# A change to a kernel

A Trainium2 kernel in raw Bass. Each change is traced through the code before it is run; then its result is given, and at the end why.

## The inputs

From the reference program:

~~~python
D_MODEL = 1024
BATCH = 1
SEQ = 1024
DEPTH = 1
DEC_BATCH = 8
DEC_SEQ = 4
PAST_LEN = 8192
PAGE_SIZE = 128
N_BRANCH = 4
BRANCH_W = D_MODEL // 2
CONV_A_W = 3
A_GROUPS = 8
RET_HEADS = 4
RET_DK = BRANCH_W // RET_HEADS
RET_DV = BRANCH_W // RET_HEADS
ROPE_BASE = 10000.0
CONV_C_W = 31
C_GROUPS = 8
ML_HEADS = 4
ML_DK = BRANCH_W // ML_HEADS
CHUNK = 128
EPS = 1e-6
N_IN = 16 * BRANCH_W + 2 * ML_HEADS + N_BRANCH * D_MODEL
kernel_name = "hybrid_gated_parallel_conv_retnet_conformer_mlstm_step"
_drawn_inputs = setup_inputs
def setup_inputs(seed: int = 0) -> dict:
    key = jax.random.key(seed)
    ks = jax.random.split(key, 24)
    W = BRANCH_W
    f32 = jnp.float32
    def nrm(k, shape, s):
        return jax.random.normal(k, shape, f32) * s
    return {
        "x_prompt": nrm(ks[0], (BATCH, SEQ, D_MODEL), 1.0),
        "x_sample": nrm(ks[1], (DEC_BATCH, DEC_SEQ, D_MODEL), 1.0),
        "state_conv_a": nrm(ks[2], (DEPTH, DEC_BATCH, CONV_A_W - 1, W), 1.0),
        "state_ret": nrm(ks[3], (DEPTH, DEC_BATCH, RET_HEADS, RET_DK, RET_DV), 0.1),
        "state_conv_c": nrm(ks[4], (DEPTH, DEC_BATCH, CONV_C_W - 1, W), 1.0),
        "state_mlstm_C": nrm(ks[5], (DEPTH, DEC_BATCH, ML_HEADS, ML_DK, ML_DK), 0.1),
        "state_mlstm_n": nrm(ks[6], (DEPTH, DEC_BATCH, ML_HEADS, ML_DK), 0.1),
        "state_mlstm_m": nrm(ks[7], (DEPTH, DEC_BATCH, ML_HEADS), 1.0),
        "norm_g": 1.0 + nrm(ks[8], (DEPTH, D_MODEL), 0.05),
        "w_in": nrm(ks[9], (DEPTH, D_MODEL, N_IN), D_MODEL ** -0.5),
        "conv_a_w": nrm(ks[10], (DEPTH, CONV_A_W, W), CONV_A_W ** -0.5),
        "conv_c_w": nrm(ks[11], (DEPTH, CONV_C_W, W), CONV_C_W ** -0.5),
        "conv_c_b": nrm(ks[12], (DEPTH, W), 0.02),
        "ln_c_g": 1.0 + nrm(ks[13], (DEPTH, W), 0.05),
        "ln_c_b": nrm(ks[14], (DEPTH, W), 0.02),
        "ret_gn_g": 1.0 + nrm(ks[15], (DEPTH, W), 0.05),
        "ml_gn_g": 1.0 + nrm(ks[16], (DEPTH, W), 0.05),
        "ml_gate_b": jnp.concatenate([nrm(ks[17], (DEPTH, ML_HEADS), 0.1),
                                      jnp.linspace(3.0, 6.0, ML_HEADS, dtype=f32)[None, :]
                                      + nrm(ks[18], (DEPTH, ML_HEADS), 0.1)], axis=-1),
        "w_br": nrm(ks[19], (DEPTH, N_BRANCH, W, D_MODEL), W ** -0.5),
        "w_out": nrm(ks[20], (DEPTH, D_MODEL, D_MODEL), D_MODEL ** -0.5),
        "final_g": 1.0 + nrm(ks[21], (D_MODEL,), 0.05),
    }
def setup_inputs(seed=0):
    import zlib
    import numpy as np
    out = dict(_drawn_inputs(seed))
    spreads = {}
    factors = {'conv_c_b': 8.0, 'ln_c_g': 5.531, 'ln_c_b': 32.543, 'ret_gn_g': 4.073, 'ml_gn_g': 3.991}
    for name, (base, spread) in spreads.items():
        noise = np.random.default_rng([zlib.crc32(name.encode()), seed]).standard_normal(out[name].shape)
        drawn = base * np.exp(spread * noise) if base else spread * noise
        out[name] = __import__('jax').numpy.asarray(drawn.astype(out[name].dtype))
    for name, factor in factors.items():
        out[name] = (out[name] * factor).astype(out[name].dtype)
    return out
~~~

## The kernel

This version passes the check below. Parts that the changes do not touch are left out, as marked.

~~~python
from contextlib import ExitStack
import concourse.bass as bass
from concourse import mybir
F32 = mybir.dt.float32
F32R = mybir.dt.float32r
ALU = mybir.AluOpType
ACT = mybir.ActivationFunctionType
P = 128
D = 1024
KD = D // P
TP, NB, TS = 1024, 8, 4
NS = NB * TS
T = TP + NS
BLK = T // 3
W = 512
HEADS = 4
CH = TP // P
EPS = 1e-6
KSCALE = float(P) ** -0.5
CW, AW = 31, 3
EXTW = TP + CW - 1 + NB * (TS + CW - 1)
CUEW = TP + AW - 1 + NB * (TS + AW - 1)
RING = 2
BANKS = 6
V_CW, V_AW, V_CB, V_LG, V_LB, V_RG, V_MG = 0, 31, 34, 35, 36, 37, 38
NV = 39
# ... lines 27 to 31 left out
def make_plan():
    units, splits, plan = [], [], []
    def split_of(src, dst):
        splits.append((src, dst))
    def unit(kind, src, *info):
# ... lines 37 to 60 stand in the diff
        return ("wa", (base + h * P) // P)
    def mlstm(h):
        return [("mq", cols(5632, h), h), ("mk", cols(6144, h), h), ("mv", cols(6656, h), h), ("mo", cols(7168, h), h)]
    def ret(h):
        return [("rq", cols(2048, h), h + 4), ("rk", cols(2560, h), h + 4), ("rv", cols(3072, h), h + 4)]
    def z(hd):
        return [("z", cols(7680, hd) if hd < 4 else cols(3584, hd - 4), hd)]
    def glu(g):
# ... lines 69 to 106 stand in the diff
    extra = []
    for s in tail:
        plan.append(s)
        if s == ("next",):
# ... lines 111 to 114 left out
    order = []
# ... lines 116 to 134 left out
    units = [(k, i, where[s]) for k, i, s in units]
    return units, full, plan
UNITS, SPLITS, PLAN = make_plan()
# ... lines 138 to 143 left out
    for kind, _, _ in UNITS:
# ... lines 145 to 152 left out
    for u, (kind, _, _) in enumerate(UNITS):
# ... lines 154 to 157 left out
    return out
SGN = running(("z", "az", "cz", "cg"))
# ... lines 160 to 169 stand in the diff
def hybrid_step(nc, xT, xtok, ngain, wa, wg, wi, wb, wo, vec, fg, gbias, c1, c2, decay, rot, ah, chist, m0, st,
                y, sa_p, sa_s, sc_p, sc_s, o_p, o_s, om_p, om_s):
    ctx = ExitStack()
    with ctx:
        base = -(-nc.sbuf_base // 32) * 32
        spot = [base]
        def at(name, shape, dt, offset):
            return nc.alloc_sbuf_tensor_at(name, shape, dt, offset=offset)
# ... lines 178 to 184 left out
        def sem(name):
            return ctx.enter_context(nc.semaphore(name))
        h_hi = sb("h_hi", [P, KD, T], F32R)
        h_lo = sb("h_lo", [P, KD, T], F32R)
        acc_at = spot[0]
        acc = sb("acc", [P, KD, T])
        o_at = spot[0]
# ... lines 192 to 197 left out
        vc = sb("vc", [P, HEADS, NV])
        eps = sb("eps", [P, 1])
# ... lines 200 to 208 stand in the diff
        buf_at = [x_at, x_at + 12 * T]
        zs_at = spot[0]
        zs = sb("zs", [P, T])
        tab_at = spot[0]
        tab = sb("tab", [P, T])
        smp = sb("smp", [P, NB, P + 1])
        rt_at = spot[0]
        rt = sb("rt", [P, CH + 1, P + 1])
        sg_at = spot[0]
# ... lines 218 to 224 stand in the diff
        t1 = sb("t1", [P, P + 1])
        cn = [sb(f"cn{i}", [P, P + 1]) for i in range(2)]
        qm = sb("qm", [P, NB * (NS + TS)])
        dk = sb("dk", [P, P + NS])
        wm = sb("wm", [NS, NB])
# ... lines 230 to 268 left out
        ext = [at("ext0", [P, EXTW], F32, buf_at[0]), at("ext1", [P, EXTW], F32, buf_at[1])]
# ... lines 270 to 273 left out
        tu = at("tu", [P, BLK], F32, buf_at[0] + 5312 + 4224)
        cc = [at(f"cc{g}", [P, T], F32, zs_at + 4 * T * g) for g in range(4)]
        assert zs_at + 16 * T <= sg_at
        ta = at("ta", [P, T], F32, small_at)
        assert small_at + 4 * T <= att_end
# ... lines 279 to 285 stand in the diff
        spot[0] = o_at
        xr = [sb(f"xr{i}", [P, D]) for i in range(2)]
# ... lines 288 to 291 left out
        assert spot[0] <= o_at + 33792
        assert max(att_end, x_at + 49152) <= nc.sbuf_usable_end, (att_end, x_at)
        bank = [ctx.enter_context(nc.psum_tensor(f"bank{i}", [P, 512], F32)) for i in range(BANKS)]
# ... lines 295 to 301 stand in the diff
        lo_done = sem("lo_done")
        blk_done = sem("blk_done")
        freed = {"A": sem("freed_by_act"), "V": sem("freed_by_dve")}
        ones_set = sem("ones_set")
        sq_done = sem("sq_done")
        ss_done = sem("ss_done")
# ... lines 308 to 314 stand in the diff
        sg_ready = sem("sg_ready")
        sg_used = sem("sg_used")
        cb_used = sem("cb_used")
        gs_ready = sem("gs_ready")
        gs_used = sem("gs_used")
# ... lines 320 to 328 left out
        pb_ready = sem("pb_ready")
        t1_ready = sem("t1_ready")
# ... lines 331 to 337 stand in the diff
        var_done = sem("var_done")
        sd_done = sem("sd_done")
# ... lines 340 to 342 left out
        smp_in = sem("smp_in")
        smp_out = sem("smp_out")
        cn_final = sem("cn_final")
# ... lines 346 to 372 left out
        def tok(b):
            return slice(b * BLK, (b + 1) * BLK)
# ... lines 375 to 384 left out
        def taps_of(e, k, width):
            tail = e[:, TP + width - 1:].rearrange("p (n t) -> p n t", n=NB)
            return e[:, k:k + TP], tail[:, :, k:k + TS]
        def halves(t):
            return t[:, 0:TP], t[:, TP:T].rearrange("p (n t) -> p n t", n=NB)
# ... lines 390 to 411 left out
        class Chain:
# ... lines 413 to 416 left out
                ins.then_inc(self.s, 1)
            def wait(self):
# ... lines 419 to 439 stand in the diff
            sp.dma_start(fgb[:, :], fg.partition_broadcast(P)).then_inc(late_in, 16)
            for i in range(9):
                r0 = i * P if i < 8 else T - P
                if i >= 2:
                    sp.wait_ge(y_sum, 2 * (i - 1))
                sp.dma_start(xr[i % 2][:, :], xtok[r0:r0 + P, :]).then_inc(xr_in[i % 2], 16)
# ... lines 446 to 478 stand in the diff
                    r = P if c < CH else NS
                    mm = pe.transpose(tb[0:r, 8 * c:8 * c + 8], gif[0:8, seg(c)], ident[0:8, 0:8])
                mm.then_inc(gate_pe, 1)
            def m3():
# ... lines 483 to 486 left out
            def m4():
# ... lines 488 to 491 left out
                pe.transpose(pb[0:4, 288:320], ff[0:NS, 32:36], ident[0:NS, 0:NS]).then_inc(gate_pe, 1)
            def m5():
                pe.wait_ge(gate_dve, 5)
                pe.matmul(tb[0:1, 0:32], cm[1][:, P - 1:P], ident[0:32, 0:32], start=True, stop=True)
                pe.matmul(tb[0:1, 32:64], ft[:, P - 1:P], ident[0:32, 0:32], start=True, stop=True).then_inc(gate_pe, 1)
            def m6():
# ... lines 498 to 501 left out
                for h in range(HEADS):
                    mm = pe.matmul(tb[:, 192 + 8 * h:200 + 8 * h], ident[0:4, h:h + 1].to_broadcast([4, P]), dms[:, :],
                                   start=True, stop=True)
                mm.then_inc(gate_pe, 1)
            def m7():
                pe.wait_ge(gate_dve, 7)
                pe.transpose(pb[:, 0:32], nm[:, :], ident[0:32, 0:32])
                for i in range(3):
                    mm = pe.transpose(pb[0:NS, 32 + 4 * i:36 + 4 * i], rs[:, i, :], ident[0:4, 0:4])
                mm.then_inc(gate_pe, 1)
            def mw(c):
                t = tb if c % 2 else pb
                pe.wait_ge(gate_dve, max(8, 7 + c))
                for h in range(HEADS):
                    r = 4 * c + h
                    mm = pe.matmul(t[:, h * P:(h + 1) * P], ident[0:32, r:r + 1].to_broadcast([32, P]), nm[:, :],
                                   start=True, stop=True)
                mm.then_inc(gate_pe, 1)
            def mws():
                pe.wait_ge(gate_dve, 15)
                for h in range(HEADS):
                    mm = pe.matmul(pb[0:NS, h * NS:(h + 1) * NS], ident[0:4, h:h + 1].to_broadcast([4, NS]), rs[:, 0, :],
                                   start=True, stop=True)
                mm.then_inc(gate_pe, 1)
# ... lines 526 to 528 left out
            def a(hd, c):
# ... lines 530 to 545 left out
                pe.matmul(tb[0:r, 3 * P:3 * P + r], k[:, s], q[:, s], start=True, stop=True).then_inc(tb_ready, 1)
            def b(hd, c):
# ... lines 548 to 553 left out
                if c == 0:
                    pe.wait_ge(cn_final, 2 * hd + 1)
# ... lines 556 to 563 left out
            def bs1(hd):
                e, n = width(hd), attn(hd, CH)
                pe.wait_ge(kv_ready, n + 1)
# ... lines 567 to 573 stand in the diff
                state_half(hd, 0)
            def state_half(hd, half):
# ... lines 576 to 585 stand in the diff
                pe.wait_ge(norm_done, hd + 1)
                if half == 0:
                    pe.wait_ge(upd_done, 2 * hd + 2)
                    for g, t in ((0, tb), (1, pb)):
                        for c in range(4):
                            mm = pe.transpose(t[:, c * P:(c + 1) * P], rt[:, 4 * g + c, 0:P], ident)
                        mm.then_inc(pt_ready, 1)
                else:
                    pe.wait_ge(pt_used, 3 * hd + 1)
                    pe.transpose(tb[:, 0:NS], rt[0:NS, CH, 0:P], ident[0:NS, 0:NS]).then_inc(pt_ready, 1)
            def ln1(b):
# ... lines 597 to 600 left out
                for g in range(4):
                    mm = pe.matmul(tb[:, 0:BLK], ones[:, :], cc[g][:, tok(b)], start=(g == 0), stop=(g == 3))
                mm.then_inc(ln_pe, 1)
            def ln2(b):
                pe.wait_ge(ln_act, 2 * b + 1)
                for g in range(4):
                    mm = pe.matmul(pb[:, 0:BLK], ones[:, :], lnsq[:, g, :], start=(g == 0), stop=(g == 3))
                mm.then_inc(ln_pe, 1)
# ... lines 609 to 613 left out
            for i in range(9):
# ... lines 615 to 618 left out
                for q in range(4):
                    out = ring[2 * (i % 4) + q // 2][:, 256 * (q % 2):256 * (q % 2) + 256]
                    for k in range(KD):
                        if i == 0 and q == 2 and k == 4:
                            pe.wait_ge(lo_done, NSPL)
                        cols = slice(256 * (k % 4), 256 * (k % 4) + 256)
# ... lines 625 to 631 left out
                        mm = pe.matmul(out, h_lo[:, k, s], hi, start=False, stop=(k == KD - 1))
                    if q % 2:
                        mm.then_inc(y_pe, 1)
        @block.scalar
        def _(act):
            own = Chain(act, act_step)
            nxt = [0]
            def split_hi(n):
                src, dst = SPLITS[n]
                size = src_of(src).shape[-1]
                act.wait_ge(w_in[n % RING], 16 * (n // RING + 1))
                if dst[0] == "ring" and dst[1] >= RING:
                    act.wait_ge(blk_done, 3 * (dst[1] - RING) + 3)
                if dst[0] == "last":
                    act.wait_ge(blk_done, 3 * (NU + dst[1] - RING) + 3)
# ... lines 647 to 651 left out
                if dst == ("keep", 5):
                    act.wait_ge(acc_final, 1)
                act.activation(dst_of(dst, size)[0], stage[n % RING][:, 0:size], ACT.Copy).then_inc(hi_done, 1)
            def next_():
# ... lines 656 to 675 stand in the diff
                    act.wait_ge(sg_used, n - 1)
                act.activation(sg[n % 2][:, :], src, ACT.Sigmoid).then_inc(sg_ready, 1)
            def blk(u, b):
                kind, info, _ = UNITS[u]
                n = 3 * u + b
                ps = bank[n % BANKS][:, 0:BLK]
                if kind in ("mk", "mv", "rq", "rk", "au", "ab", "p"):
                    return
                act.wait_ge(blk_done, n + 1)
                if kind == "if":
                    if b == 0:
                        act.wait_ge(const_in, 80)
                    act.activation(gif[0:8, tok(b)], ps[0:8, :], ACT.Identity, bias=gb[:, :]).then_inc(freed["A"], 1)
                elif kind in ("mq", "mo", "rv"):
                    hd = info[0]
                    dst = {"mq": qkv[hd % 2][:, 0], "mo": ob[hd % 2][:, :], "rv": qkv[hd % 2][:, 2]}[kind]
                    act.activation(dst[:, tok(b)], ps, ACT.Copy).then_inc(freed["A"], 1)
                    if kind in ("mo", "rv") and b == 2:
                        act.wait_ge(freed["A"], FREED[n][1])
                        act.sem_inc(qkv_act, 1)
                elif kind in ("z", "az", "cz"):
                    sigmoid_to_sg(u, b, ps)
                elif kind in ("cv", "ac"):
                    m = CBN[(u, b)]
                    if m >= 3:
                        act.wait_ge(cb_used, m - 2)
                    act.activation(cb[:, tok(b)], ps, ACT.Copy).then_inc(freed["A"], 1)
                elif kind == "cg":
                    sigmoid_to_sg(u, b, ps)
                    act.wait_ge(sg_ready, SGN[(u, b)] + 1)
                    act.sem_inc(freed["A"], 1)
                elif kind == "g":
                    m = GN[(u, b)]
                    if m >= 3:
                        act.wait_ge(gs_used, m - 2)
                    if info[1] == 0:
                        act.wait_ge(olo_done, 4 * info[0] + 4)
                    act.activation(gs[info[0]][:, tok(b)], ps, ACT.Sigmoid).then_inc(freed["A"], 1)
            def m1():
                act.wait_ge(freed["A"], 3)
                act.sem_inc(gate_act, 1)
            def m2():
                act.wait_ge(gate_dve, 2)
                own(act.activation(ef[:, :], lf[:, :], ACT.Exp, scale=-1.0))
                own.wait()
                act.activation(ef[:, :], ef[:, :], ACT.Ln, bias=1.0).then_inc(gate_act, 1)
            def m7():
# ... lines 723 to 725 left out
            def mw(c):
                act.wait_ge(gate_dve, 9 + c)
                act.activation(wt[:, c, :, :], wt[:, c, :, :], ACT.Exp).then_inc(gate_act, 1)
            def mws():
                act.wait_ge(gate_dve, 17)
                act.activation(wts[:, :, :], wts[:, :, :], ACT.Exp).then_inc(gate_act, 1)
            def a(hd, c):
# ... lines 733 to 741 left out
                if c < CH:
                    own(act.activation(kw[0:r, :], tb[0:r, 0:P], ACT.Copy, scale=ws(c)[0:r]))
                if hd < 4:
                    if c == 0 and hd:
                        act.wait_ge(norm_done, hd)
# ... lines 747 to 759 stand in the diff
                inter, _, _ = head(hd)
                n, e, r = attn(hd, c), width(hd), (P if c < CH else NS)
# ... lines 762 to 764 left out
                act.activation(t1[0:r, 0:e], pb[0:r, P + 1:P + 1 + e], ACT.Copy, scale=inter(c)[0:r]).then_inc(t1_ready, 1)
            def as_(hd):
                a(hd, CH)
            def bs1(hd):
                inter, _, _ = head(hd)
                e = width(hd)
# ... lines 771 to 780 stand in the diff
            def split_out(n, src, k):
                act.wait_ge(gated, n + 1)
                act.activation(o_hi[:, k, :], src[:, :], ACT.Copy).then_inc(ohi_done, 1)
            def pt(hd, half):
                if half:
                    split_out(hd, zs, hd % 4)
            def tap0(g):
                act.wait_ge(ext_full, 3 * g + 3)
                act.wait_ge(hist_in, 16 * (g + 1))
                if g == 0:
                    act.wait_ge(olo_done, 8)
                    act.wait_ge(gs_used, 48)
                    act.wait_ge(smp_out, 16 * 8)
                for src, dst in zip(taps_of(ext[g % 2], 0, CW), halves(cc[g])):
                    act.activation(dst, src, ACT.Identity, scale=vc[:, g, V_CW:V_CW + 1],
                                   bias=vc[:, g, V_CB:V_CB + 1]).then_inc(tap0_done, 1)
            def ln1(b):
# ... lines 798 to 805 left out
            def ln2(b):
                act.wait_ge(ln_pe, 2 * b + 2)
                act.activation(lnr[:, :], pb[:, 0:BLK], ACT.Sqrt, bias=eps[:, :]).then_inc(ln_act, 1)
            def ln3(g):
                act.wait_ge(ln_dve, 6)
                if g:
# ... lines 812 to 818 stand in the diff
                    g = info[0]
                    split_out((8 if kind == "az" else 12) + g, ta if kind == "az" else cc[g], g)
            walk({"blk": blk_and_out, "next": next_, "extra": lambda i: next_(), "m1": m1, "m2": m2, "m7": m7, "mw": mw,
                  "mws": mws, "a": a, "b": b, "as": as_, "bs1": bs1, "pr": pr, "pt": pt, "tap0": tap0,
# ... lines 823 to 825 left out
            act.wait_ge(blk_done, 3 * LASTG + 3)
            act.wait_ge(freed["V"], FREED[-1][1])
            act.wait_ge(acc_final, 1)
            def fin(i):
                s = seg(i)
                act.activation(h_hi[:, :, s], acc[:, :, s], ACT.Copy).then_inc(fin_hi, 1)
            fin(0)
            fin(1)
            for i in range(9):
# ... lines 835 to 839 left out
                act.activation(junk[:, :], yt[i % 2][:, :], ACT.Square, accum_out=ss[:, i, 0:1]).then_inc(y_sq, 1)
                act.wait_ge(y_sq, i + 1)
                act.activation(ss[:, i, 1:2], ss[:, i, 0:1], ACT.Sqrt, scale=1.0 / D, bias=eps[:, :]).then_inc(y_act, 1)
# ... lines 843 to 848 left out
        def _(pool):
            nxt = [0]
            def split_lo(n):
                src, dst = SPLITS[n]
# ... lines 853 to 855 left out
                pool.tensor_tensor(lo, stage[n % RING][:, 0:size], hi.bitcast(F32), ALU.subtract).then_inc(lo_done, 1)
            def next_():
                if nxt[0] < NSPL:
                    split_lo(nxt[0])
# ... lines 860 to 868 stand in the diff
                pool.wait_ge(cn_final, 2 * hd + 2)
                pool.dma_start(o_p[hd], cn[hd % 2][:, :]).then_inc(cn_out[hd % 2], 16)
                if hd < 7:
                    pool.wait_ge(smp_out, 16 * (hd + 1))
                    pool.dma_start(smp[:, :, :], st[hd + 1]).then_inc(smp_in, 16)
            def split_out(n, src, k):
                pool.wait_ge(ohi_done, n + 1)
                pool.tensor_tensor(o_lo[:, k, :], src[:, :], o_hi[:, k, :].bitcast(F32), ALU.subtract).then_inc(olo_done, 1)
# ... lines 877 to 883 stand in the diff
                    pool.wait_ge(gate_act, 13)
                    pool.dma_start(tab[:, :], rot).then_inc(tab_in, 16)
                if kind == "z" and b == 0 and g >= 4:
                    if g > 4:
                        pool.wait_ge(sw_ready, attn(g, 0))
                    pool.dma_start(dk[:, :], decay[g - 4]).then_inc(decay_in, 16)
                if kind == "cg" and b == 2:
                    if g == 0:
                        pool.dma_start(ext[0][:, TP + CW - 1:].rearrange("p (n t) -> p n t", n=NB)[:, :, 0:CW - 1],
                                       chist[:, 0]).then_inc(hist_in, 16)
                    pool.wait_ge(ext_full, 3 * g + 3)
                    pool.wait_ge(hist_in, 16 * (g + 1))
                    e = ext[g % 2]
                    pool.dma_start(sc_p[:, g], e[:, TP:TP + CW - 1]).then_inc(ext_out[g % 2], 16)
                    pool.dma_start(sc_s[:, g], e[:, TP + CW - 1:].rearrange("p (n t) -> p n t", n=NB)[:, :, TS:]).then_inc(ext_out[g % 2], 16)
# ... lines 899 to 904 stand in the diff
                    pool.dma_start(ext[g % 2][:, TP + CW - 1:].rearrange("p (n t) -> p n t", n=NB)[:, :, 0:CW - 1],
                                   chist[:, g]).then_inc(hist_in, 16)
                if b == 2 and kind in ("az", "cz"):
                    split_out((8 if kind == "az" else 12) + g, ta if kind == "az" else cc[g], g)
                    if kind == "az" and g == 3:
                        pool.wait_ge(cao_done, 4)
                        pool.dma_start(sa_p, cao[:, :, 0:2]).then_inc(misc_out, 16)
                        pool.dma_start(sa_s, cao[:, :, 2:18]).then_inc(misc_out, 16)
            def m7():
# ... lines 914 to 924 left out
        @block.vector
# ... lines 926 to 945 stand in the diff
            own(dve.memset(ex[:, :, :], 0.0))
# ... lines 947 to 952 left out
            def rotate(ps, dst, b, n):
# ... lines 954 to 957 left out
                own(TT(dst[hw:P, :], ps[0:hw, :], s, ALU.mult))
                TT(rb[hw:P, :], ps[hw:P, :], c, ALU.mult).then_inc(freed["V"], 1)
                own.wait()
                own(TT(dst[0:hw, :], dst[0:hw, :], rb[0:hw, :], ALU.subtract))
# ... lines 962 to 968 stand in the diff
                free = lambda ins: ins.then_inc(freed["V"], 1)
                if kind in ("if", "mq", "mo", "rv", "cv", "ac", "g"):
                    return
                if kind in ("mk", "mv"):
                    hd = info[0]
                    dve.wait_ge(blk_done, n + 1)
# ... lines 975 to 981 left out
                elif kind in ("rq", "rk"):
                    hd = info[0]
                    dve.wait_ge(blk_done, n + 1)
# ... lines 985 to 988 left out
                elif kind == "z":
# ... lines 990 to 993 left out
                    TT(zs[:, tok(b)], ps, sg[m % 2][:, :], ALU.mult).then_inc(sg_used, 1)
                    dve.wait_ge(sg_used, m + 1)
# ... lines 996 to 1101 left out
            def m4():
# ... lines 1103 to 1134 left out
            def m5():
# ... lines 1136 to 1145 left out
            def m6():
# ... lines 1147 to 1154 left out
            def m7():
# ... lines 1156 to 1170 left out
            def mw(c):
# ... lines 1172 to 1179 left out
            def mws():
# ... lines 1181 to 1186 left out
            def a(hd, c):
                n, h, r = attn(hd, c), hd % 4, (P if c < CH else NS)
                if c == 0:
                    if hd >= 2:
                        dve.wait_ge(cn_out[hd % 2], 16 * (hd // 2))
                    dve.memset(cn[hd % 2][:, :], 0.0).then_inc(cn_final, 1)
                    dve.wait_ge(cn_final, 2 * hd + 1)
                    if hd == 0:
# ... lines 1195 to 1211 stand in the diff
                w_ = (wt[:, c, h, :] if c < CH else wts[:, h, :]) if hd < 4 else \
                    (dk[:, 0:P] if c < CH else dk[0:NS, P:P + NS])
# ... lines 1214 to 1219 stand in the diff
                dec = head(hd)[2](c)
                dve.wait_ge(t1_ready, n + 1)
                s = cn[hd % 2]
                if c == CH - 1:
                    dve.scalar_tensor_tensor(s[:, 0:e], s[:, 0:e], dec, pb[:, 258:258 + e], ALU.mult, ALU.add).then_inc(cn_final, 1)
# ... lines 1225 to 1228 left out
                if c == CH - 1:
                    dve.wait_ge(cn_final, 2 * hd + 2)
                dve.sem_inc(num_done, 1)
            def state_half(hd, half):
                e = width(hd)
                dve.wait_ge(upd_ready, 2 * hd + 1 + half)
                for i in range(4):
                    src = tb[:, 129 * i:129 * i + e] if i < 3 else pb[:, 258:258 + e]
# ... lines 1237 to 1241 left out
            def bs1(hd):
# ... lines 1243 to 1248 left out
            def bs2(hd):
                state_half(hd, 1)
            def pn(hd):
# ... lines 1252 to 1283 left out
            def pt(hd, half):
                gain = vc[:, hd % 4, (V_MG if hd < 4 else V_RG):(V_MG if hd < 4 else V_RG) + 1]
                parts = [(tb, slice(0, 512)), (pb, slice(512, 1024))] if half == 0 else [(tb, slice(TP, T))]
                for i, (t, s) in enumerate(parts):
                    dve.wait_ge(pt_ready, 3 * hd + 1 + i + 2 * half)
                    w_ = s.stop - s.start
                    own(dve.scalar_tensor_tensor(zs[:, s], t[:, 0:w_], gain, zs[:, s], ALU.mult, ALU.mult))
                    own.wait()
# ... lines 1292 to 1305 stand in the diff
                for g in range(4):
                    own(TT(cc[g][:, tok(b)], cc[g][:, tok(b)], tb[:, 0:BLK], ALU.subtract))
                own.wait()
                dve.sem_inc(ln_dve, 1)
            def ln2(b):
# ... lines 1311 to 1317 left out
            def ln3(g):
# ... lines 1319 to 1332 left out
            def fin(i):
                s = seg(i)
                dve.wait_ge(fin_hi, i + 1)
                TT(h_lo[:, :, s], acc[:, :, s], h_hi[:, :, s].bitcast(F32), ALU.subtract).then_inc(fin_lo, 1)
# ... lines 1337 to 1387 left out
def kernel(x_prompt, x_sample, state_conv_a, state_ret, state_conv_c, state_mlstm_C, state_mlstm_n, state_mlstm_m,
# ... lines 1389 to 1393 left out
    def arr(x):
        return np.asarray(x)
# ... lines 1396 to 1403 left out
    vec = np.concatenate([arr(conv_c_w)[0], arr(conv_a_w)[0], arr(conv_c_b), arr(ln_c_g), arr(ln_c_b), arr(ret_gn_g),
                          arr(ml_gn_g)])
    states = np.zeros((8, P, NB, P + 1), np.float32)
    states[0:4, :, :, 0:P] = arr(state_mlstm_C)[0].transpose(1, 2, 0, 3)
    states[0:4, :, :, P] = arr(state_mlstm_n)[0].transpose(1, 2, 0)
# ... lines 1409 to 1415 stand in the diff
    }
    k = _constants(np)
    ins |= {"c1": k["c1"], "c2": k["c2"], "decay": k["decay"], "rot": k["rot"]}
    ins |= {"ah": feat(arr(state_conv_a)[0]), "chist": feat(arr(state_conv_c)[0]), "m0": arr(state_mlstm_m)[0].T,
# ... lines 1420 to 1446 left out
~~~

## The check

Each version is built for the chip and then run in the instruction-level simulator with its race detector on. The run must end, and the outputs must be finite and agree with the reference within bounds. A version can fail by a data race, a semaphore race, a deadlock, NaN or inf, wrong values, a read of memory that it has not written, or a refusal by the build. The simulator fills memory that was never written with NaN and refuses most reads of bytes that still belong to an earlier tile.

## Change 1, to the kernel above

~~~diff
--- before.py
+++ after.py
@@ -37,24 +37,28 @@
         units.append((kind, info, len(splits)))
         split_of(src, ("ring", len(units) - 1))
     def phase(group, tasks):
-        tasks = list(tasks)
-        first = len(units)
+        first, at = len(units), 0
         for g in group:
             unit(*g)
         for u in range(first, len(units)):
             for b in range(3):
-                plan.append(("blk", u, b))
-                if b == 2:
-                    plan.append(("next",))
-                if tasks:
-                    for t in tasks.pop(0):
-                        plan.append(t)
-        for more in tasks:
-            plan.extend(more)
+                for half in range(2):
+                    plan.append(("blk", u, b, half))
+                    if b == 2 and half:
+                        plan.append(("next",))
+                    plan.extend(tasks.pop(at, ()))
+                    at += 1
+        for more in sorted(tasks):
+            plan.extend(tasks[more])
+    def spread(steps, start, stride):
+        out = {}
+        for i, s in enumerate(steps):
+            out.setdefault(int(start + i * stride), []).extend(s)
+        return out
     def attention(hd):
         t = [[("a", hd, 0)]]
         t += [[("b", hd, c - 1), ("a", hd, c)] for c in range(1, CH)]
-        t += [[("b", hd, CH - 1), ("as", hd)], [("bs1", hd)], [("bs2", hd), ("pn", hd)],
+        t += [[("b", hd, CH - 1), ("as", hd)], [("bs1", hd)], [("bs2", hd)], [("pn", hd)],
               [("pr", hd)], [("pt", hd, 0)], [("pt", hd, 1)]]
         return t
     def cols(base, h):
@@ -69,38 +73,38 @@
         return [("cv", cols(4096, g), g), ("cg", cols(4608, g), g)]
     def branch_a(g):
         return [("ac", cols(512, g), g), ("au", cols(1024, g), g), ("ab", cols(0, g), g), ("az", cols(1536, g), g)]
-    def project(n, order, tasks):
+    def project(n, order):
         group = []
         for j in range(KD):
             group += [("g", ("wg", n * KD + j), order, j), ("p", ("wb", n * KD + j), order, j)]
-        phase(group, tasks)
-    gates = [[], [], []] + [[("m1",)], [("m2",)], [("m3",)], [("m4",)], [("m5",)], [("m6",)], [("m7",)]]
-    gates += [[("mw", 2 * i), ("mw", 2 * i + 1)] for i in range(4)] + [[("mws",)]]
-    phase([("if", ("wi", 0))] + mlstm(0), gates)
+        return group
+    gates = [[("m1",)], [("m2",)], [("m3",)], [("m4",)], [("m5",)], [("m6",)], [("m7",)]]
+    gates += [[("mw", i)] for i in range(CH)] + [[("mws",)]]
+    phase([("if", ("wi", 0))] + mlstm(0), spread(gates, 6, 1.5))
     for h in range(1, 4):
-        phase(z(h - 1) + mlstm(h), attention(h - 1))
-    phase(z(3) + ret(0), attention(3))
-    project(3, 0, [])
+        phase(z(h - 1) + mlstm(h), spread(attention(h - 1), 0, 2))
+    p = project(3, 0)
+    phase(z(3) + ret(0) + p[:1], spread(attention(3), 0, 1.85))
+    phase(p[1:], {})
     for h in range(1, 4):
-        phase(z(h + 3) + ret(h), attention(h + 3))
-    phase(z(7) + glu(0), attention(7))
-    project(1, 1, [])
-    def taps(g, blocks):
-        per = -(-(CW - 1) // blocks)
-        out = [[("tap", g, 1 + i * per, min(CW, 1 + (i + 1) * per))] for i in range(blocks) if 1 + i * per < CW]
-        out[0].insert(0, ("tap0", g))
-        return out
+        phase(z(h + 3) + ret(h), spread(attention(h + 3), 0, 1.6))
+    p = project(1, 1)
+    phase(z(7) + glu(0) + p[:1], spread(attention(7), 0, 1.45))
+    phase(p[1:], {})
+    def taps(g):
+        return [[("tap0", g), ("tap", g, 1)]] + [[("tap", g, k)] for k in range(2, CW)]
     for g in range(1, 4):
-        phase(glu(g) + branch_a(g - 1), taps(g - 1, 16))
-    phase(branch_a(3), taps(3, 12))
-    ln = [[], []]
+        phase(glu(g) + branch_a(g - 1), spread(taps(g - 1), 0, 1.15))
+    tasks = spread(taps(3), 0, 1.3)
     for b in range(3):
-        ln += [[("ln1", b)], [], [("ln2", b)], []]
-    ln += [[("ln3", g)] for g in range(4)]
-    project(0, 2, ln)
-    phase([("cz", cols(5120, g), g) for g in range(4)], [])
+        tasks[44 + 8 * b] = [("ln1", b)]
+        tasks[48 + 8 * b] = [("ln2", b)]
+    for g in range(4):
+        tasks[72 + 4 * g] = [("ln3", g)]
+    phase(branch_a(3) + project(0, 2), tasks)
+    phase([("cz", cols(5120, g), g) for g in range(4)], {})
     body = len(plan)
-    project(2, 3, [])
+    phase(project(2, 3), {})
     cut = len(splits)
     tail, n = plan[body:], 0
     del plan[body:]
@@ -160,10 +164,6 @@
 CBN = running(("cv", "ac"))
 GN = running(("g",))
 PN = running(("p",))
-def sg_before(hd):
-    at = PLAN.index(("as", hd))
-    return sum(s[0] == "blk" and UNITS[s[1]][0] in ("z", "az", "cz", "cg") for s in PLAN[:at])
-SG_BEFORE = [sg_before(hd) for hd in range(8)]
 OSPLIT = {"M": 0, "R": 4, "A": 8, "C": 12}
 def attn(hd, c):
     return hd * (CH + 1) + c
@@ -200,9 +200,9 @@
         ng = sb("ng", [P, KD])
         ss = sb("ss", [P, 9, 2])
         x_at = spot[0]
-        xt = at("xt", [P, KD, T], F32, o_at)
-        sq = [at(f"sq{i}", [P, T], F32, acc_at + 4 * T * i) for i in range(2)]
-        rstd_b = at("rstd_b", [P, T], F32, acc_at + 8 * T)
+        xt = at("xt", [P, 3, KD, BLK], F32, o_at)
+        sq = [at(f"sq{i}", [P, KD, BLK], F32, acc_at + 4 * KD * BLK * i) for i in range(2)]
+        rstd_b = at("rstd_b", [P, T], F32, acc_at + 8 * KD * BLK)
         ones = sb("ones", [P, P])
         x_at = spot[0]
         qkv = [sb(f"qkv{i}", [P, 3, T]) for i in range(2)]
@@ -218,7 +218,8 @@
         sg = [sb(f"sg{i}", [P, BLK]) for i in range(2)]
         small_at = spot[0]
         rb = at("rb", [P, BLK], F32, sg_at)
-        kx = at("kx", [NS, 4, P], F32, sg_at)
+        v1s = at("v1s", [P, P + 1], F32, o_at + 12 * T)
+        kx = at("kx", [P, NB, P], F32, o_at + 28 * T)
         v1 = sb("v1", [P, P + 1])
         kw = sb("kw", [P, P])
         sw = sb("sw", [P, P])
@@ -279,7 +280,8 @@
         lnsq = at("lnsq", [P, 4, BLK], F32, buf_at[1])
         lnr = at("lnr", [P, BLK], F32, buf_at[0])
         sl = cb
-        gs = [zs, zs, ta, at("gs3", [P, T], F32, x_at + 40960)]
+        gs0 = at("gs0", [P, T], F32, buf_at[1])
+        gs = [gs0, gs0, ta, at("gs3", [P, T], F32, x_at + 40960)]
         tp = [None, tu, tu, at("tp3", [P, BLK], F32, x_at + 45184)]
         wx_hi = [at(f"wx_hi{i}", [P, D], F32R, x_at + 8192 * i) for i in range(6)]
         wx_lo = [at(f"wx_lo{i}", [P, D], F32R, x_at + 8192 * i + 4096) for i in range(6)]
@@ -295,7 +297,7 @@
         tb = ctx.enter_context(nc.psum_tensor("tb", [P, 512], F32))
         pb = ctx.enter_context(nc.psum_tensor("pb", [P, 512], F32))
         ident = cst[:, C_ID:C_ID + P]
-        xt_in = [sem(f"xt_in{k}") for k in range(KD)]
+        xt_in = [sem(f"xt_in{i}") for i in range(6)]
         const_in = sem("const_in")
         w_in = [sem(f"w_in{i}") for i in range(RING)]
         hi_done = sem("hi_done")
@@ -308,7 +310,8 @@
         sqrt_done = sem("sqrt_done")
         hn_done = sem("hn_done")
         hh_done = sem("hh_done")
-        hl_done = sem("hl_done")
+        hl_dve = sem("hl_dve")
+        hl_pool = sem("hl_pool")
         act_step = sem("act_step")
         dve_step = sem("dve_step")
         pool_step = sem("pool_step")
@@ -331,7 +334,6 @@
         num_done = sem("num_done")
         qkv_act = sem("qkv_act")
         qkv_dve = sem("qkv_dve")
-        kx_dve = sem("kx_dve")
         kx_ready = sem("kx_ready")
         upd_ready = sem("upd_ready")
         upd_done = sem("upd_done")
@@ -419,21 +421,22 @@
                 self.eng.wait_ge(self.s, self.n)
         @block.sync
         def _(sp):
-            for k in range(KD):
-                sp.dma_start(xt[:, k, :], xT[:, k, :]).then_inc(xt_in[k], 16)
-                if k == 1:
+            for i in range(6):
+                b, k0 = i // 2, 4 * (i % 2)
+                sp.dma_start(xt[:, b, k0:k0 + 4, :], xT[b, :, k0:k0 + 4, :]).then_inc(xt_in[i], 16)
+                if i == 1:
+                    sp.dma_start(ng[:, :], ngain).then_inc(const_in, 16)
                     sp.dma_start(cst[:, :], c1).then_inc(const_in, 16)
                     sp.dma_start(vc[:, :, :], vec).then_inc(const_in, 16)
             sp.dma_start(m0t[:, :], m0).then_inc(const_in, 16)
             sp.dma_start(gb[:, :], gbias).then_inc(const_in, 16)
-            sp.dma_start(ng[:, :], ngain).then_inc(const_in, 16)
             for n, (src, _) in enumerate(SPLITS):
                 if n >= RING:
                     sp.wait_ge(lo_done, n - RING + 1)
                 ap = src_of(src)
                 sp.dma_start(stage[n % RING][:, 0:ap.shape[-1]], ap).then_inc(w_in[n % RING], 16)
                 if n == 1:
-                    sp.wait_ge(hn_done, KD)
+                    sp.wait_ge(hn_done, 6)
                     sp.dma_start(cst2[:, :], c2).then_inc(late_in, 16)
             sp.wait_ge(blk_done, 3 * NU)
             sp.wait_ge(olo_done, 16)
@@ -446,33 +449,42 @@
         @block.tensor
         def _(pe):
             pe.wait_ge(ones_set, 1)
-            for k in range(KD):
-                pe.wait_ge(sq_done, k + 1)
-                for b in range(3):
-                    mm = pe.matmul(bank[b][:, 0:BLK], ones[:, :], sq[k % 2][:, tok(b)], start=(k == 0), stop=(k == KD - 1))
+            for b in range(3):
+                for k in range(KD):
+                    if k % 4 == 0:
+                        pe.wait_ge(sq_done, 2 * b + k // 4 + 1)
+                    mm = pe.matmul(tb[:, 0:BLK] if b == 0 else pb[:, 0:BLK] if b == 1 else bank[5][:, 0:BLK], ones[:, :],
+                                   sq[b % 2][:, k, :], start=(k == 0), stop=(k == KD - 1))
                 mm.then_inc(ss_done, 1)
-            def blk(u, b):
+            def blk(u, b, half):
                 kind, info, s = UNITS[u]
                 n = 3 * u + b
+                if half:
+                    return blk_half(u, b, 1)
                 if b == 0:
                     pe.wait_ge(lo_done, s + 1)
-                if n == 0:
-                    pe.wait_ge(hl_done, KD)
+                if u == 0:
+                    pe.wait_ge(hl_dve, b + 1)
+                    pe.wait_ge(hl_pool, b + 1)
                 if kind == "p" and b == 0 and info[1] == 0:
                     pe.wait_ge(olo_done, 4 * info[0] + 4)
                 if n >= BANKS:
                     e, c = FREED[n - BANKS]
                     pe.wait_ge(freed[e], c)
-                nk = 4 if kind == "p" else KD
+                blk_half(u, b, 0)
+            def blk_half(u, b, half):
+                kind = UNITS[u][0]
+                n, nk = 3 * u + b, (4 if kind == "p" else KD)
                 a_hi, a_lo = (o_hi, o_lo) if kind == "p" else (h_hi, h_lo)
-                for k in range(nk):
+                for k in range(nk // 2 * half, nk // 2 * (half + 1)):
                     hi = w_hi[u % RING][:, k * P:(k + 1) * P]
                     lo = w_lo[u % RING][:, k * P:(k + 1) * P]
                     out = bank[n % BANKS][:, 0:BLK]
                     pe.matmul(out, hi, a_hi[:, k, tok(b)], start=(k == 0), stop=False)
                     pe.matmul(out, hi, a_lo[:, k, tok(b)], start=False, stop=False)
                     mm = pe.matmul(out, lo, a_hi[:, k, tok(b)], start=False, stop=(k == nk - 1))
-                mm.then_inc(blk_done, 1)
+                if half:
+                    mm.then_inc(blk_done, 1)
             def m1():
                 pe.wait_ge(gate_act, 1)
                 for c in range(CH + 1):
@@ -567,7 +579,6 @@
                 pe.wait_ge(sw_ready, n + 1)
                 pe.wait_ge(num_done, n)
                 pe.wait_ge(smp_in, 16 * (hd + 1))
-                pe.wait_ge(kx_ready, 2 * hd + 1)
                 pe.matmul(pb[0:NS, 0:e], sw[0:NS, 0:NS], v1[0:NS, 0:e], start=True, stop=True)
                 for i in range(NB):
                     pe.matmul(pb[0:NS, P + 1:P + 1 + e], qm[:, NS * i:NS * i + NS], smp[:, i, 0:e], start=(i == 0), stop=(i == NB - 1))
@@ -576,10 +587,9 @@
                 e = width(hd)
                 for i in range(4):
                     out = tb[:, 129 * i:129 * i + e] if i < 3 else pb[:, 258:258 + e]
-                    mm = pe.matmul(out, kx[:, i, :], v1[0:NS, 0:e], start=True, stop=True)
+                    mm = pe.matmul(out, kx[:, 4 * half + i, :], v1s[:, 0:e], start=True, stop=True)
                 mm.then_inc(upd_ready, 1)
             def bs2(hd):
-                pe.wait_ge(kx_ready, 2 * hd + 2)
                 pe.wait_ge(upd_done, 2 * hd + 1)
                 state_half(hd, 1)
             def pt(hd, half):
@@ -656,20 +666,26 @@
                 if nxt[0] < NSPL:
                     split_hi(nxt[0])
                     nxt[0] += 1
-            for k in range(KD):
-                act.wait_ge(xt_in[k], 16)
-                if k >= 2:
-                    act.wait_ge(ss_done, k - 1)
-                act.activation(sq[k % 2][:, :], xt[:, k, :], ACT.Square).then_inc(sq_done, 1)
+            for i in range(6):
+                b, k0 = i // 2, 4 * (i % 2)
+                act.wait_ge(xt_in[i], 16)
+                if b == 2:
+                    act.wait_ge(ss_done, 1)
+                act.activation(sq[b % 2][:, k0:k0 + 4, :], xt[:, b, k0:k0 + 4, :], ACT.Square).then_inc(sq_done, 1)
+            def root(b):
+                act.wait_ge(ss_done, b + 1)
+                act.activation(rstd_b[:, tok(b)], (tb, pb, bank[5])[b][:, 0:BLK], ACT.Sqrt, scale=0.5,
+                               bias=eps[:, :]).then_inc(sqrt_done, 1)
+            act.wait_ge(ones_set, 2)
+            root(0)
             next_()
             next_()
-            act.wait_ge(ss_done, KD)
-            act.wait_ge(ones_set, 2)
             for b in range(3):
-                act.activation(rstd_b[:, tok(b)], bank[b][:, 0:BLK], ACT.Sqrt, scale=0.5, bias=eps[:, :]).then_inc(sqrt_done, 1)
-            for k in range(KD):
-                act.wait_ge(hn_done, k + 1)
-                act.activation(h_hi[:, k, :], xt[:, k, :], ACT.Copy).then_inc(hh_done, 1)
+                for i in range(2):
+                    act.wait_ge(hn_done, 2 * b + i + 1)
+                    act.activation(h_hi[:, 4 * i:4 * i + 4, tok(b)], xt[:, b, 4 * i:4 * i + 4, :], ACT.Copy).then_inc(hh_done, 1)
+                    if i == 0 and b < 2:
+                        root(b + 1)
             def sigmoid_to_sg(u, b, src):
                 n = SGN[(u, b)]
                 if n >= 2:
@@ -747,13 +763,8 @@
                     own(act.activation(so[0:r, c, :], tb[0:r, 2 * P:3 * P], ACT.Sigmoid))
                 own(act.activation(v1[0:r, 0:P], tb[0:r, P:2 * P], ACT.Copy))
                 if c == CH:
-                    act.wait_ge(kx_dve, hd + 1)
-                    act.wait_ge(sg_used, SG_BEFORE[hd])
-                    for i in range(4):
-                        own(act.activation(kx[:, i, :], tb[0:NS, 0:P], ACT.Copy, scale=wm[:, i:i + 1]))
-                    own(act.activation(kw[0:NS, :], tb[0:NS, 0:P], ACT.Copy))
-                    own.wait()
-                    act.sem_inc(kx_ready, 1)
+                    act.wait_ge(cn_final, 2 * hd + 2)
+                    own(act.activation(v1s[0:r, 0:P], tb[0:r, P:2 * P], ACT.Copy))
                 own.wait()
                 act.sem_inc(kv_ready, 1)
             def b(hd, c):
@@ -771,10 +782,6 @@
                 act.wait_ge(upd_ready, 2 * hd + 1)
                 act.wait_ge(num_done, attn(hd, CH))
                 act.activation(t1[0:NS, 0:e], pb[0:NS, P + 1:P + 1 + e], ACT.Copy, scale=inter(CH)[0:NS]).then_inc(t1_ready, 1)
-                for i in range(4):
-                    own(act.activation(kx[:, i, :], kw[0:NS, :], ACT.Copy, scale=wm[:, 4 + i:5 + i]))
-                own.wait()
-                act.sem_inc(kx_ready, 1)
             def pr(hd):
                 act.wait_ge(var_done, hd + 1)
                 act.activation(rstd[:, :], mv[:, :, 1], ACT.Sqrt, bias=eps[:, :]).then_inc(sd_done, 1)
@@ -812,7 +819,9 @@
                     act.wait_ge(ln_dve, 6 + g)
                 act.activation(sl[:, :], cc[g][:, :], ACT.Sigmoid, scale=vc[:, g, V_LG:V_LG + 1],
                                bias=vc[:, g, V_LB:V_LB + 1]).then_inc(ln_act, 1)
-            def blk_and_out(u, b):
+            def blk_and_out(u, b, half):
+                if not half:
+                    return
                 blk(u, b)
                 kind, info, _ = UNITS[u]
                 if b == 2 and kind in ("az", "cz"):
@@ -860,9 +869,13 @@
                     nxt[0] += 1
             pool.memset(ones[:, :], 1.0 / W).then_inc(ones_set, 1)
             pool.memset(eps[:, :], EPS).then_inc(ones_set, 1)
+            pool.dma_start(smp[:, :, :], st[0]).then_inc(smp_in, 16)
             next_()
             next_()
-            pool.dma_start(smp[:, :, :], st[0]).then_inc(smp_in, 16)
+            for b in range(3):
+                pool.wait_ge(hh_done, 2 * b + 1)
+                pool.tensor_tensor(h_lo[:, 0:3, tok(b)], xt[:, b, 0:3, :], h_hi[:, 0:3, tok(b)].bitcast(F32),
+                                   ALU.subtract).then_inc(hl_pool, 1)
             def upd(hd):
                 pool.wait_ge(upd_done, 2 * hd + 2)
                 pool.dma_start(o_s[hd], smp[:, :, :]).then_inc(smp_out, 16)
@@ -877,7 +890,9 @@
             def pt(hd, half):
                 if half:
                     split_out(hd, zs, hd % 4)
-            def blk(u, b):
+            def blk(u, b, half):
+                if not half:
+                    return
                 kind, info, _ = UNITS[u]
                 g = info[0] if info else 0
                 if kind == "z" and b == 0 and g == 3:
@@ -899,6 +914,7 @@
                 if kind == "cv" and b == 0 and g >= 1:
                     if g == 1:
                         pool.dma_start(ahist[:, :, :, :], ah).then_inc(ahist_in, 16)
+                        pool.wait_ge(gs_used, 48)
                     else:
                         pool.wait_ge(conv_done, g - 1)
                         pool.wait_ge(ext_out[g % 2], 32 * (g // 2))
@@ -926,20 +942,26 @@
         def _(dve):
             own = Chain(dve, dve_step)
             TT = dve.tensor_tensor
+            def lower(b):
+                dve.wait_ge(hh_done, 2 * b + 2)
+                TT(h_lo[:, 3:8, tok(b)], xt[:, b, 3:8, :], h_hi[:, 3:8, tok(b)].bitcast(F32), ALU.subtract).then_inc(hl_dve, 1)
             for b in range(3):
                 dve.wait_ge(sqrt_done, b + 1)
                 own(dve.reciprocal(rstd_b[:, tok(b)], rstd_b[:, tok(b)]))
-            own.wait()
-            for s in xt_in:
-                dve.wait_ge(s, 16)
-            dve.wait_ge(const_in, 80)
-            for k in range(KD):
-                dve.scalar_tensor_tensor(xt[:, k, :], xt[:, k, :], ng[:, k:k + 1], rstd_b[:, :], ALU.mult,
-                                         ALU.mult).then_inc(hn_done, 1)
-            for k in range(KD):
-                dve.wait_ge(hh_done, k + 1)
-                TT(h_lo[:, k, :], xt[:, k, :], h_hi[:, k, :].bitcast(F32), ALU.subtract).then_inc(hl_done, 1)
-            dve.wait_ge(hl_done, KD)
+                own.wait()
+                if b == 0:
+                    dve.wait_ge(const_in, 80)
+                dve.wait_ge(xt_in[2 * b], 16)
+                dve.wait_ge(xt_in[2 * b + 1], 16)
+                for k in range(KD):
+                    own(dve.scalar_tensor_tensor(xt[:, b, k, :], xt[:, b, k, :], ng[:, k:k + 1], rstd_b[:, tok(b)], ALU.mult,
+                                                 ALU.mult))
+                    if k % 4 == 3:
+                        own.wait()
+                        dve.sem_inc(hn_done, 1)
+                lower(b)
+            dve.wait_ge(hl_dve, 3)
+            dve.wait_ge(hl_pool, 3)
             own(dve.memset(v1[:, P:P + 1], 1.0))
             own(dve.memset(qm[:, :], 0.0))
             own(dve.memset(gg[:, :, :], 0.0))
@@ -962,7 +984,9 @@
                 dve.wait_ge(freed["V"], FREED[n][1])
                 own(TT(dst[hw:P, :], dst[hw:P, :], rb[hw:P, :], ALU.add))
                 own.wait()
-            def blk(u, b):
+            def blk(u, b, half):
+                if not half:
+                    return
                 kind, info, _ = UNITS[u]
                 n = 3 * u + b
                 ps = bank[n % BANKS][:, 0:BLK]
@@ -1195,17 +1219,20 @@
                         dve.wait_ge(gate_act, 13)
                         own(dve.memset(rt[:, :, :], 1.0))
                         own.wait()
-                    else:
+                    if hd % 4 == 0:
+                        own(dve.memset(v1s[:, :], 0.0))
+                        own(dve.memset(kx[:, :, :], 0.0))
+                        own.wait()
+                        own(dve.memset(v1s[0:NS, P:P + 1], 1.0))
+                        own.wait()
+                    if hd:
                         dve.wait_ge(upd_ready, 2 * hd)
                     if hd >= 4:
                         dve.wait_ge(decay_in, 16 * (hd - 3))
                 if c == CH:
                     ws = head(hd)[1](CH)
-                    if hd:
-                        dve.wait_ge(kx_ready, 2 * hd)
                     own(dve.tensor_scalar(wm[:, :], cst[0:NS, C_BM:C_BM + NB], ws[0:NS], None, ALU.mult))
                     own.wait()
-                    dve.sem_inc(kx_dve, 1)
                     qs = qkv[hd % 2][:, 0, TP:T].rearrange("p (n t) -> p n t", n=NB)
                     own(dve.tensor_copy(qm[:, :].rearrange("p (n s) -> p n s", n=NB)[:, :, 0:TS], qs))
                     own.wait()
@@ -1214,6 +1241,10 @@
                 if c:
                     dve.wait_ge(pb_ready, CH * hd + c)
                 dve.wait_ge(kv_ready, n + 1)
+                if c == CH:
+                    own(TT(kx[0:NS, :, :], tb[0:NS, 0:P].unsqueeze(1).to_broadcast([NS, NB, P]),
+                           wm[:, :].unsqueeze(2).to_broadcast([NS, NB, P]), ALU.mult))
+                    own.wait()
                 TT(sw[0:r, 0:r], tb[0:r, 3 * P:3 * P + r], w_, ALU.mult).then_inc(sw_ready, 1)
             def b(hd, c):
                 n, e = attn(hd, c), width(hd)
@@ -1292,14 +1323,13 @@
                     dve.sem_inc(pt_used, 1)
                 if half:
                     dve.sem_inc(gated, 1)
-            def tap(g, k0, k1):
-                if k0 == 1:
+            def tap(g, k):
+                if k == 1:
                     dve.wait_ge(tap0_done, 2 * g + 2)
-                for k in range(k0, k1):
-                    for src, dst in zip(taps_of(ext[g % 2], k, CW), halves(cc[g])):
-                        own(dve.scalar_tensor_tensor(dst, src, vc[:, g, V_CW + k:V_CW + k + 1], dst, ALU.mult, ALU.add))
-                    own.wait()
-                if k1 == CW:
+                for src, dst in zip(taps_of(ext[g % 2], k, CW), halves(cc[g])):
+                    own(dve.scalar_tensor_tensor(dst, src, vc[:, g, V_CW + k:V_CW + k + 1], dst, ALU.mult, ALU.add))
+                own.wait()
+                if k == CW - 1:
                     dve.sem_inc(conv_done, 1)
             def ln1(b):
                 dve.wait_ge(ln_pe, 2 * b + 1)
@@ -1409,7 +1439,7 @@
     states[4:8, :, :, 0:P] = arr(state_ret)[0].transpose(1, 2, 0, 3)
     wo = arr(w_out)[0].reshape(2, 4, P, 4, 256).transpose(3, 0, 2, 1, 4).reshape(8, P, D)
     ins = {
-        "xT": x.T.reshape(KD, P, T).transpose(1, 0, 2), "xtok": x, "ngain": arr(norm_g)[0].reshape(KD, P).T,
+        "xT": x.T.reshape(KD, P, 3, BLK).transpose(2, 1, 0, 3), "xtok": x, "ngain": arr(norm_g)[0].reshape(KD, P).T,
         "wa": tiles(w[:, 0:8192], P), "wg": tiles(w[:, 8200:], P), "wi": tiles(w[:, 8192:8320], P),
         "wb": np.concatenate([tiles(arr(w_br)[0, n], P) for n in range(4)]), "wo": wo, "vec": feat(vec),
         "fg": arr(final_g), "gbias": arr(ml_gate_b).T,
~~~

### Trace

1. The hunks in order.
- `phase` emits each block as two halves and runs tasks at half-step indices; `spread` places the tasks. `attention` now has `bs2` and `pn` apart.
- `project` returns a group. Its first unit, a `g`, joins the phases of attention 3 and attention 7.
- Taps go one at a time; the layer-norm tasks sit at fixed indices; `SG_BEFORE` goes.
- `xt` and `sq` become block-major, and `rstd_b` moves behind them.
- `kx` and a new `v1s` go into the `o_at` area; `gs[0]` and `gs[1]` move from `zs` to `gs0` at `buf_at[1]`.
- `xt_in` has 6 semaphores, `hl_done` splits in two, `kx_dve` goes.
- SP loads, PE square sums (`tb`, `pb`, `bank[5]`) and PE half blocks change; PE drops its waits on `kx_ready`.
- ACT norm, `v1s` copy and half guard; Pool early `smp` load, `h_lo` part, half guard and a `gs_used` wait; DVE norm, memsets, `kx` product and `tap`. The host lays out `xT` by block.

2. Norm space. `sq` takes 2 × 8 × 352 × 4 = 22528 bytes at `acc_at`, and `rstd_b` starts at 8·KD·BLK = 22528 and takes 4224, ending at 26752, inside the 33792 of `acc`. The layout `[P, 3, KD, BLK]` of `xt` matches the host's `transpose(2, 1, 0, 3)`, whose result is [3, P, KD, BLK] and is indexed `xT[b, :, k0:k0 + 4, :]`. The shapes agree.

3. Norm ordering. ACT makes six squares; b = 2 reuses `sq[0]` after `ss_done` 1. PE waits `sq_done` 1, 2, 3, 4, 5, 6. `root(0)` needs `ss_done` 1 and `ones_set` 2. DVE block b waits `sqrt_done` b+1 and both `xt_in`, and counts `hn_done` to 2b+1 and 2b+2; ACT converts each half. Could ACT and DVE block each other? `root(b+1)` comes after the first half of b and needs only PE sums, which depend on squares alone. No cycle. `const_in` still counts five DMAs, 80.

4. Does PE overwrite `bank[5]` before ACT reads it? Block n = 5 follows u = 0, b = 2, which waits `hl_dve` 3; that follows `sqrt_done` 3. Ordered. Pool needs `hh_done` 2b+1 for k 0..2 and DVE needs 2b+2 for k 3..7; each covers what it reads.

5. `kx` and `v1s` space. 12·T = 12672 is the byte offset of slot 3 of a four-slot hi buffer, and 28·T = 29568 that of slot 3 of a following lo buffer (16896 + 12672); `kx` takes 4096 of 4224 bytes. The declarations of `o_hi` and `o_lo` are left out, so this placement is inferred. Heads 0..2 write slots 0..2. Head 3 writes slot 3 only after `gated`, which DVE raises after waiting `upd_ready` 8. At head 4 DVE clears both again after its `p` blocks waited `blk_done`, so on this reading the projection has finished with the slot.

6. `kx` and `v1s` ordering. ACT waits `cn_final` 2·hd+2 before copying `v1s`; DVE reaches that count after `upd_ready` 2·hd at `a(hd, 0)`, so PE's earlier reads are over. `("b", hd, CH - 1)` precedes `("as", hd)` on every engine, so that wait can be met. DVE writes `kx` after `kv_ready` and before `sw_ready`, and `bs1` on PE waits both. The product reads one PSUM tensor and one SBUF tensor, which is legal: the Trainium skill's PSUM page allows VectorE at most one tensor input from PSUM. The memsets supply zeros in rows 32..127 and ones in the count column.

7. First phase: 16 gate steps at `int(6 + 1.5 i)` run from 6 to 28 of 30 half steps. `m1` falls after the three `if` blocks. PE, ACT and DVE skip or split halves at the same places, so a task between halves waits on no unfinished block by itself.

8. `rb` shares bytes with `sg[0]`. Does attention still order ACT's next sigmoid after the rotation? At stride 1.6, `pn` is step 11, `int(17.6)` = 17, after the last `rk` half; ACT's `pr` at 19 waits `var_done`. It is ordered.

9. The phase `z(3) + ret(0) + p[:1]` with `spread(attention(3), 0, 1.85)`. Half-step indices: `z` 0–5, `rq` 6–11, `rk` 12–17, `rv` 18–23, `g` 24–29. Attention has 1 + 7 + 4 + 3 = 15 steps, so `("pt", 3, 0)` is step 13 at `int(24.05)` = 24 and `("pt", 3, 1)` is step 14 at `int(25.9)` = 25. `phase` appends the block first, then the tasks of that index. So the plan has `("blk", g, 0, 1)` before `("pt", 3, 1)`.

10. What does ACT wait for in that `g` block? `blk_and_out` skips half 0 and calls `blk` at half 1. The kept lines are `if info[1] == 0: act.wait_ge(olo_done, 4 * info[0] + 4)`. The unit carries info (order, j) = (0, 0), so ACT waits `olo_done` ≥ 4.

11. Who raises `olo_done` to 4? Pool's `split_out(n, ...)` adds one per call after `pool.wait_ge(ohi_done, n + 1)`. Heads 0, 1, 2 give 3. The fourth needs `ohi_done` 4, from ACT's `split_out(3, zs, 3)` in `pt(3, 1)`. That call lies later in ACT's own stream, behind the wait. ACT stays at `olo_done` 3 of 4; Pool waits for `ohi_done` 4 and neither advances. Could some other printed line raise either count earlier? The calls for n ≥ 8 come with `az` and `cz`, far later. Nothing closes this.

12. In the version before, `phase(z(3) + ret(0), attention(3))` appended leftover tasks before `project(3, 0, [])`, so `pt(3, 1)` preceded the first `g`. The wait protected `zs` as `gs[0]`; `gs[0]` moved, while the wait remains.

13. The second case, stride 1.45: `z` 0–5, `cv` 6–11, `cg` 12–17, `g` 18–23. The first `g` half 1 is index 19; `pt(7, 1)` is `int(20.3)` = 20. ACT would wait `olo_done` 8 with 7 available. The same fault a second time, never reached.

14. Remaining places. Order 2 waits `olo_done` 12 after the `az` blocks, whose split-outs come earlier in the stream; no cycle there. `tap` keeps its order and its `conv_done` count. The `walk` body and the plan's reordering of splits are left out; the printed ACT handlers follow plan order by their names.

15. The self-wait in step 11 holds on every schedule, since one in-order stream waits for its own later instruction. The earlier places found no race. The forecast is a deadlock at the first gate block of the first projection.

Verdict before the run: it deadlocks (chance of passing: 4 in 100).

### Result

The version deadlocked.

~~~text
DeadlockException: Deadlock detected!
simulate(): machine quiescent with 19 timeline(s) still parked — deadlock:
  core 0 I-11861: parked on SemWait { wait: SyncWait { sync_type: semaphore, id: 132, ant_name: Some("olo_done"), wait_mode: sem_ge_imm, wait_value: Some(4), wait_reg: None }, receive_overhead_ns: 8 }
  core 0 I-13345: parked on SemWait { wait: SyncWait { sync_type: semaphore, id: 131, ant_name: Some("ohi_done"), wait_mode: sem_ge_imm, wait_value: Some(4), wait_reg: None }, receive_overhead_ns: 35 }
[cut]
~~~

## Trying a fix

Steps 9 to 11 found it: `olo_done` 4 (I-11861) is ACT's first-`g` wait; `ohi_done` 4 (I-13345) is Pool's. The list is cut. Step 13's order 1 needs the same cure. Only orders 2 and 3, whose gates keep their old buffers, keep the wait; `gs0` is not a split source.

~~~diff
--- before.py
+++ after.py
@@ -725,5 +725,5 @@
                     if m >= 3:
                         act.wait_ge(gs_used, m - 2)
-                    if info[1] == 0:
+                    if info[0] >= 2 and info[1] == 0:
                         act.wait_ge(olo_done, 4 * info[0] + 4)
                     act.activation(gs[info[0]][:, tok(b)], ps, ACT.Sigmoid).then_inc(freed["A"], 1)
~~~

ACT now reaches `pt(3, 1)` and `pt(7, 1)`, and PE's first `p` still waits for the splits. The risk is `gs0`, which overlays q in `qkv[1]` of heads 3 and 7. ACT's `bs1` waits `upd_ready`, behind PE's last q read and DVE's `qm` copy, before either gate. Pool's `gs_used` 48 guards `ext[1]`. Left-out lines and a fault hidden behind the deadlock remain possible. Chance of passing: 80 in 100.

The patched version passed the check.

The pass confirms that ACT's wait closed the cycle at order 0. The same edit removed the wait for order 1, which no run reached, so that case rests on the count in step 13. It does not prove each `gs0` overlay alone, and the patched version was not run on a chip. The patch cures the fault and gives up no printed part of the change. The first try's "`olo_done` 4 (I-11861) is ACT's first-`g` wait" is surer than the message: PE's wait at the first `p` block asks for the same count. The code shows no further place to mend.

## Why change 1 failed

An in-order stream must not wait for a count that its own later instruction has to bring about. Before the change, `phase(z(3) + ret(0), attention(3))` emitted every attention task before `project(3, 0, [])`, so the wait followed `pt`. A chip would hang too: ACT's queue is strict FIFO by the Trainium skill's tensor engine page; not run.

The trace in hindsight. The forecast was right. Steps 9 to 11 decided it. Step 13's second case recounts correctly (`int(20.3)` = 20 against the block's 19); the failing run never reached it, and the patched version covers it, since order 1 is also below 2. Step 5 rested on an inferred layout of `o_hi` and `o_lo`, whose declarations are left out, and step 14 left `walk` and the reordering of splits open; the later pass shows no fault there in the simulator.

To carry over. When a schedule change moves an instruction earlier in an in-order engine stream, check every wait in front of it for a count that depends on a later instruction of that same stream; when a buffer moves, check which of its old guard waits remain.
